# A change to a kernel

A Trainium2 kernel in Tile. Each change is traced through the code before it is run; then its result is given, and at the end why.

## The inputs

From the reference program:

~~~python
D_MODEL = 2048
BATCH = 1
SEQ = 256
DEPTH = 1
SGU_WIDTH = D_MODEL // 2
SGU_CHUNK = 128
SGU_GROUPS = 8
SGU_GROUP_DIM = SGU_WIDTH // SGU_GROUPS
HY_WIDTH = D_MODEL // 2
HY_ORDER = 2
HY_SHORT = 3
HY_EMB = 33
HY_BANDS = (HY_EMB - 1) // 2
HY_FILTER_HIDDEN = 64
HY_DIRS = 2
HY_DECAY_TARGET = 1e-2
HY_FAST_DECAY = 0.3
HY_SLOW_DECAY = 1.5
HY_FILTER_INIT_SCALE = 0.05
N_BRANCHES = 2
D_FF = 4 * D_MODEL
IN_WIDTH = 2 * SGU_WIDTH + (HY_ORDER + 1) * HY_WIDTH + N_BRANCHES * D_MODEL
N_MOD = 6
DEEPNORM_ALPHA = (2.0 * DEPTH) ** 0.25
DEEPNORM_BETA = (8.0 * DEPTH) ** -0.25
LN_EPS = 1e-5
DEPTH_2 = 2
N_MIXERS = 4
WIDTH = D_MODEL
EPS = 1e-6
CONV_WIDTH = 31
HG_HEAD_DIM = 128
HG_HEADS = WIDTH // HG_HEAD_DIM
HG_CHUNK = 64
DA_HEAD_DIM = 128
DA_HEADS = WIDTH // (2 * DA_HEAD_DIM)
DA_V_DIM = 2 * DA_HEAD_DIM
ROPE_THETA = 500000.0
ROPE_DIM = DA_HEAD_DIM // 4
Q_BLOCK = 128
FN_GROUPS = 8
FN_GROUP_DIM = WIDTH // FN_GROUPS
N_CONV = len(range(0, DEPTH_2, N_MIXERS))
def setup_inputs(seed=0):
    out = dict(first_inputs(seed))
    for name, value in second_inputs(seed + 1).items():
        if name != "x":
            out[name + "_2"] = value
    return out
def setup_inputs(seed=0):
    import zlib
    import numpy as np
    out = dict(_drawn_inputs(seed))
    spreads = {}
    factors = {'b_ada': 5.045,
     'b_in': 8.0,
     'sgu_ln_g': 8.0,
     'sgu_ln_b': 41.454,
     'sgu_b': 8.0,
     'hy_conv_b': 8.0,
     'hy_w1': 5.436,
     'hy_b1': 8.0,
     'hy_w2': 4.649,
     'hy_b2': 8.0,
     'hy_freq': 8.0,
     'hy_w3': 4.556,
     'b_o': 5.813,
     'b_m1': 8.0,
     'b_m2': 5.63,
     'conv_norm_2': 3.957,
     'conv_dw_b_2': 2.985,
     'conv_ln_g_2': 5.181,
     'conv_ln_b_2': 5.761,
     'hgrn_o_norm_2': 46.968,
     'hgrn_norm_2': 3.548,
     'hgrn_lb_fwd_2': 3.014,
     'hgrn_lb_bwd_2': 3.115}
    for name, (base, spread) in spreads.items():
        noise = np.random.default_rng([zlib.crc32(name.encode()), seed]).standard_normal(out[name].shape)
        drawn = base * np.exp(spread * noise) if base else spread * noise
        out[name] = __import__('jax').numpy.asarray(drawn.astype(out[name].dtype))
    for name, factor in factors.items():
        out[name] = (out[name] * factor).astype(out[name].dtype)
    return out
~~~

## The kernel

This version passes the check below. Parts that the changes do not touch are left out, as marked.

~~~python
import math
from collections import deque
import numpy as np
import concourse.bacc as bacc
import concourse.bass as bass
import concourse.tile as tile
from concourse import mybir
from concourse.bass_utils import run_bass_kernel_spmd
F32 = mybir.dt.float32
F32R = mybir.dt.float32r
I32 = mybir.dt.int32
U8 = mybir.dt.uint8
AF = mybir.ActivationFunctionType
OP = mybir.AluOpType
AX = mybir.AxisListType
PSUM = bass.MemoryType.PSUM
D = 2048
T = 256
# ... lines 19 to 22 left out
C2 = float(np.float32(np.floor((TWO_PI - C1) * 2 ** 21) / 2 ** 21))
C3 = float(np.float32(TWO_PI - C1 - C2))
# ... lines 25 to 36 left out
    OFF[_n] = _o
    _o += _w
NPAR = _o
BIG = [("w_ada", 96), ("w_in", 72), ("w_br", 16), ("w_o", 16), ("w_m1", 64), ("w_m2", 64),
       ("conv_in", 48), ("conv_out", 16), ("hgrn_in", 80), ("hgrn_out", 16)]
LEAD = 4
ZH = [[16 + half * 4 + p * 8 + i for p in (2, 0, 1) for i in range(4)] for half in range(2)]
def spread(main, late, skip=0):
    out = main[:skip]
    main = main[skip:]
    q = 0
    for i, s in enumerate(main):
        out.append(s)
        while q < len(late) and (i + 1) * len(late) >= (q + 1) * (len(main) - 1):
            out.append(late[q])
            q += 1
    return out + late[q:]
def conv_order():
    z = list(range(32, 48))
    return z[:ZFRONT] + spread([p * 16 + j for j in range(16) for p in (0, 1)],
                               z[ZFRONT:16 - ZTAIL]) + z[16 - ZTAIL:]
def make_plan():
    ada = [[("w_ada", v * 16 + k) for k in range(16)] for v in range(6)]
    plan = []
    main = [("w_in", m) for m in ZH[1] + list(range(8, 16)) + list(range(0, 8))]
    for j in range(LEAD):
        main += [("w_in", 40 + j), ("w_in", 56 + j)]
    for j in range(16):
        main.append(("w_br", j))
        if j + LEAD < 16:
            main += [("w_in", 40 + j + LEAD), ("w_in", 56 + j + LEAD)]
    late = ada[2] + ada[4] + ada[3] + ada[5]
    plan += spread(main[:28], late[:EARLY]) + spread(main[28:], late[EARLY:64 - REST])
    plan += spread([("w_o", j) for j in range(16)], late[64 - REST:], 2)
    main = []
    for c in range(4):
        main += [("w_m1", c * 16 + j) for j in range(16)]
        main += [("w_m2", j * 4 + c) for j in range(16)]
    plan += main
    plan += [("conv_in", m) for m in conv_order()]
    plan += [("conv_out", j) for j in range(16)]
    for j in range(16):
        plan += [("hgrn_in", p * 16 + j) for p in range(4)]
    plan += [("hgrn_in", 64 + j) for j in range(16)]
    plan += [("hgrn_out", j) for j in range(16)]
    return plan
class Kernel:
    def __init__(self, nc, tc, A, out):
        self.nc, self.tc, self.A, self.out = nc, tc, A, out
        self.side = deque()
# ... lines 87 to 89 left out
        self.nprep = 0
    def col(self, name, j=0, n=1):
        o = OFF[name] + j
        return self.par[:, o:o + n]
    def start_stream(self):
        self.plan = make_plan()
        self.pos = 0
        self.mains = 0
        self.todo = deque(p for p in self.plan if p[0] != "w_ada")
        self.todo_ada = deque(p for p in self.plan if p[0] == "w_ada")
        self.ready = deque()
        self.ready_ada = deque()
        self.prepped = deque()
        self.first = deque()
        for k in range(16):
            self.first.extend([("w_ada", 16 + k), ("w_ada", k), ("w_s", k)])
        self.arrived = deque()
        for pool in (self.wp, self.gp):
            for _ in range(NADA if pool is self.gp else NW):
                self.fetch_first(pool)
    def load(self, pool, tag, name, i):
        t = pool.tile([128, KT, 128], F32, name=tag, tag=tag)
        n = self.A[name].shape[-1] // 128
        self.nc.sync.dma_start(t[:, :n], self.A[name][i].rearrange("p (k m) -> p k m", m=128))
        return t
    def fetch(self):
        if self.todo:
            name, i = self.todo.popleft()
            self.ready.append([name, i, self.load(self.wp, "w", name, i), 0])
    def fetch_ada(self):
        if self.todo_ada:
            name, i = self.todo_ada.popleft()
            self.ready_ada.append(self.load(self.gp, "wa", name, i))
    def fetch_first(self, pool):
        if self.first:
            name, i = self.first.popleft()
            self.arrived.append((name, i, self.load(pool, "w" if pool is self.wp else "wa", name, i),
                                 pool))
        elif pool is self.wp:
# ... lines 129 to 135 left out
    def prep(self):
        e = self.ready[0]
        name, i, w, half = e
        nc = self.nc
        src = w[:, half * 8:half * 8 + 8, :]
        self.nprep += 1
        if self.xh and self.nprep % (NWH + NX) < NX:
            t = self.xh.tile([128, 2, 8, 128], F32R, name="whx", tag="whx", bufs=NX)
        else:
            t = self.hp.tile([128, 2, 8, 128], F32R, name="wh", tag="wh")
        nc.scalar.activation(t[:, 0], src, AF.Copy)
        nc.vector.tensor_tensor(t[:, 1], src, t[:, 0].bitcast(F32), op=OP.subtract)
        self.prepped.append((name, i, half, t))
        self.mains += 1
        e[3] += 1
        if half == 1:
            self.ready.popleft()
            self.fetch()
    def top_up(self, n):
        while self.mains < n and self.ready:
            self.prep()
    def take(self, name, i, half=0):
        while not self.prepped:
            self.prep()
        a, b, c, t = self.prepped.popleft()
        assert (a, b, c) == (name, i, half), (a, b, c, name, i, half)
        self.mains -= 1
        if half == 1:
            self.pos += 1
        return t
    def next_is(self, name):
        return self.pos < len(self.plan) and self.plan[self.pos][0] == name
    def add(self, gen):
        self.side.append(gen)
        return gen
    def tick(self):
        done = []
        for g in list(self.side):
            try:
                next(g)
            except StopIteration:
                done.append(g)
        for g in done:
            self.side.remove(g)
        if self.serial:
            if next(self.serial[0], "end") == "end":
                self.serial.popleft()
        self.adas()
    def adas(self):
        while self.next_is("w_ada"):
# ... lines 186 to 192 left out
    def drain(self, gen):
        while gen in self.side:
            self.tick()
    def flush(self):
        while self.side or self.serial:
# ... lines 198 to 200 left out
            self.tick()
    def a8(self, pool=None):
        return (pool or self.ap).tile([128, 2048], F32, name="a8", tag="a8")
    def acts(self, n=2, pool=None):
        ts = [self.a8(pool).rearrange("p (k t) -> p k t", t=T) for _ in range(n)]
        return [ts[k // 8][:, k % 8, :] for k in range(8 * n)]
    def acts_r(self, n=2, pool=None):
        ts = [(pool or self.ap).tile([128, 8, T], F32R, name="a8", tag="a8", bufs=NA if pool is None else 2) for _ in range(n)]
        return [t[:, k, :] for t in ts for k in range(8)]
    def split_ext(self, G, B):
# ... lines 211 to 214 left out
        hi, lo = [[self.ap.tile([128, 8, T + 2], F32R, name="a8", tag="a8") for _ in range(2)]
                  for _ in range(2)]
        for i in range(2):
            src = gb[:, :, i * 8:i * 8 + 8].rearrange("p v k -> p k v")
            nc.vector.tensor_copy(hi[i][:, :, T:], src)
            nc.vector.tensor_tensor(lo[i][:, :, T:], src, hi[i][:, :, T:].bitcast(F32), op=OP.subtract)
        return [(hi[k // 8][:, k % 8, :], lo[k // 8][:, k % 8, :]) for k in range(16)]
    def split_acts(self, n=2, pool=None):
        return list(zip(self.acts_r(n, pool), self.acts_r(n, pool)))
    def split(self, src, pair, eng=None, first=None):
        nc = self.nc
        hi, lo = pair
        if first is None:
            nc.scalar.activation(hi, src, AF.Copy)
        else:
            first(hi)
        (eng or nc.vector).tensor_tensor(lo, src, hi.bitcast(F32), op=OP.subtract)
    def mmt(self):
        return self.pm.tile([128, 512], F32, name="mm", tag="mm")
    def aux(self):
        return self.px.tile([128, 512], F32, name="aux", tag="aux")
# ... lines 236 to 243 left out
    def mm8(self, out, w, acts, start=True, stop=True):
        for k in range(8):
            self.mmk(out, w, k, acts[k], start and k == 0, stop and k == 7)
    def slots(self, keys, acts, evac, group=2, hold=0, mid=None):
# ... lines 248 to 276 left out
    def one(self, key, acts, ps=None):
# ... lines 278 to 280 left out
        ps = ps[:, :acts[0][0].shape[-1]]
# ... lines 282 to 285 left out
        for half, out, acts in ((0, out0, acts0), (1, out1, acts1)):
# ... lines 287 to 296 left out
        self.nc.vector.scalar_tensor_tensor(w, w, 1.0, self.cond, op0=OP.mult, op1=OP.mult,
                                            accum_out=self.dots[:, v, k:k + 1])
# ... lines 299 to 306 left out
    def stats_start(self, which, mean=True):
# ... lines 308 to 332 left out
    def stats_sum(self, st, src, o):
# ... lines 334 to 337 left out
        for i, a in enumerate(src):
            for b in range(2):
                c = 4 * i + 2 * b + o
                self.nc.tensor.matmul(st["st"][:, c:c + 1], a[:, b * 128:b * 128 + 128],
                                      self.ones[:, 0:1], start=True, stop=True)
    def stat_fin(self, st, eps):
        return list(self.stat_steps(st, eps))[-1]
    def stat_steps(self, st, eps):
# ... lines 346 to 352 left out
        nc.vector.tensor_reduce(v[:, 0:n], st["st"][:, 0:2 * n].rearrange("p (a j) -> p a j", j=2),
                                op=OP.add, axis=AX.X)
        nc.vector.tensor_scalar(v[:, 4:4 + n], v[:, 0:n], 1.0 / D, None, op0=OP.mult)
        if mean:
            nc.vector.tensor_tensor(v[:, 8:10], v[:, 4:6], v[:, 4:6], op=OP.mult)
            nc.vector.tensor_tensor(v[:, 10:12], v[:, 6:8], v[:, 8:10], op=OP.subtract)
# ... lines 359 to 370 left out
        bc = self.aux()
        for i in range(n):
            nc.tensor.matmul(bc[:, i * 128:i * 128 + 128], self.ones, dg[:, i, :], start=True,
                             stop=True)
        yield bc
    def run(self):
        nc, tc, A = self.nc, self.tc, self.A
        import contextlib
        with contextlib.ExitStack() as es:
            cp = es.enter_context(tc.tile_pool(name="consts", bufs=1))
            self.wp = es.enter_context(tc.tile_pool(name="wp", bufs=NW))
            self.hp = es.enter_context(tc.tile_pool(name="hp", bufs=NWH))
            self.dp = es.enter_context(tc.tile_pool(name="dp", bufs=1, space=bass.MemoryType.DRAM))
            self.ap = es.enter_context(tc.tile_pool(name="ap", bufs=NA))
            self.tp = es.enter_context(tc.tile_pool(name="tp", bufs=4))
            self.pa = self.tp
            self.pm = es.enter_context(tc.tile_pool(name="pm", bufs=4, space=PSUM))
            self.px = es.enter_context(tc.tile_pool(name="px", bufs=3, space=PSUM))
            es.enter_context(tc.manual_schedule())
            self.st0 = self.px.tile([128, 512], F32, name="st", tag="st", bufs=1)
            self.par = cp.tile([128, NPAR], F32, name="par")
            self.ident = cp.tile([128, 128], F32, name="ident")
            self.ones = cp.tile([128, 128], F32, name="ones")
            nc.vector.memset(self.ones, 1.0)
# ... lines 395 to 401 left out
            with tc.tile_pool(name="gp", bufs=NADA) as self.gp:
                self.cond = self.gp.tile([128, 2048], F32, name="cond", tag="cond", bufs=1)
                with tc.tile_pool(name="pa", bufs=1) as self.pa:
# ... lines 405 to 413 left out
            with tc.tile_pool(name="ph", bufs=2) as self.ph:
                self.rp = self.ph
                self.phase_hgrn()
# ... lines 417 to 438 stand in the diff
        acc = [a[:, o:o + T] for a in acc for o in (0, T)]
        def prepare(k):
# ... lines 441 to 443 left out
                self.fetch_first(pool)
            w, pool = self.take_first("w_s", k)
# ... lines 446 to 452 stand in the diff
                                    op=OP.add)
            m1, m0 = self.mod[:, 1, k:k + 1], self.mod[:, 0, k:k + 1]
            t = self.tmp()
            nc.vector.tensor_scalar(t, x[k], m1, m0, op0=OP.mult, op1=OP.add)
            nc.scalar.activation(h[k][0], x[k], AF.Identity, bias=m0, scale=m1)
            nc.vector.tensor_tensor(h[k][1], t, h[k][0].bitcast(F32), op=OP.subtract)
# ... lines 459 to 462 left out
        for k in range(16):
            nxt = prepare(k + 1) if k < 15 else None
# ... lines 465 to 470 stand in the diff
                wt = ws[i // 6]
                mm(acc[i], wt[:, 0, i % 6, :], h[k][0], start=k == 0 and i % 2 == 0, stop=False)
# ... lines 473 to 475 left out
        for _ in filt:
# ... lines 477 to 479 left out
    def load_x(self):
        x = self.acts()
# ... lines 482 to 484 left out
    def load_half(self, x, k):
        self.nc.scalar.dma_start(self._pair(x, k), self.A["xt"][:, k * 256:k * 256 + 2048])
    def _pair(self, acts, k):
        a = acts[k]
        return bass.AP(tensor=a.tensor, offset=a.offset, ap=[a.ap[0], [1, 2048]])
    def lower_bounds(self):
# ... lines 491 to 494 left out
        tab = self.par[:, o:o + 64].rearrange("p (d r j) -> p d r j", d=2, r=2)
# ... lines 496 to 498 left out
        tt = nc.vector.tensor_tensor
        tt(v(0), t0, t1, op=OP.max)
        tt(v(1), t0, v(0), op=OP.subtract)
        tt(v(2), t1, v(0), op=OP.subtract)
        nc.scalar.activation(v(1), v(1), AF.Exp)
        nc.scalar.activation(v(2), v(2), AF.Exp)
        tt(v(3), v(1), v(2), op=OP.add)
        nc.vector.reciprocal(v(4), v(3))
        tt(v(1), v(1), v(4), op=OP.mult)
        tt(v(2), v(2), v(4), op=OP.mult)
        tt(v(3), v(1), v(2), op=OP.add)
        tt(v(6), v(3), v(1), op=OP.subtract)
        nc.vector.tensor_scalar(v(7), v(6), -1.0, 1.0, op0=OP.mult, op1=OP.add)
    def filters(self):
        nc, A = self.nc, self.A
# ... lines 514 to 531 stand in the diff
            nc.tensor.matmul(ps[:P, :T], lhs, hid, start=True, stop=True)
            a = self.tmp(512)[:P, :]
            arg, kk = a[:, 0:256], a[:, 256:512]
            nc.vector.tensor_scalar(arg, ps[:P, :T], fe[:P, 448 + o:449 + o], fe[:P, 450:451],
                                    op0=OP.add, op1=OP.mult)
            nc.vector.tensor_scalar(kk, arg, 1.0 / TWO_PI, None, op0=OP.mult)
            nc.vector.tensor_scalar(kk, kk, MAGIC, None, op0=OP.add)
            nc.vector.tensor_scalar(kk, kk, MAGIC, None, op0=OP.subtract)
            yield
            for c in (C1, C2, C3):
                nc.vector.scalar_tensor_tensor(arg, kk, -c, arg, op0=OP.mult, op1=OP.add)
# ... lines 543 to 546 left out
            else:
                hid = fe[:, 451:963].rearrange("p (d c) -> p d c", d=2)
                nc.gpsimd.memset(hid, 0.0)
# ... lines 550 to 557 stand in the diff
        for half, n in ((1, 0), (1, 1), (0, 0), (0, 1)):
            hsd = self.a8().rearrange("p (d b c) -> p d b c", d=2, b=2)
            o = n * 1024 + half * 512
            for b in range(2):
                s = slice(b * 128, b * 128 + 128)
                for q in range(2):
                    ps = self.aux()
# ... lines 565 to 568 left out
                    c = half * 512 + q * T
                    tt(f.rearrange("p (d c) -> p d c", d=2), ps.rearrange("p (d c) -> p d c", d=2),
                       win[:, b, None, c:c + T].to_broadcast([128, 2, T]), op=OP.mult)
                    for d in range(2):
                        c = slice(q * T, q * T + T)
                        nc.gpsimd.tensor_tensor(hsd[:, d, b, c], f[:, 0:T], f[:, T:512],
                                                op=OP.subtract if d else OP.add)
                        if b == 0 and d == 0:
# ... lines 577 to 600 stand in the diff
        wt, b2 = [self.pa.tile([128, 8, 128], F32, name="yy", tag="yy", bufs=2) for _ in range(2)]
        nc.sync.dma_start(wt, self.A["sgwt"].rearrange("p (g q) -> p g q", g=8))
        s = self.A["sgu_b"]
        nc.sync.dma_start(b2, bass.AP(tensor=s.tensor, offset=s.offset, ap=[[0, 128], [128, 8], [1, 128]]))
        self.sgwt, self.sgb2 = wt, b2
        for _ in range(8):
            yield
        for g4 in range(2):
            ps = self.aux()
            nc.tensor.matmul(ps, self.ones, wt[:, g4 * 4:g4 * 4 + 4, :].rearrange("p g q -> p (g q)"),
                             start=True, stop=True)
            for g in range(g4 * 4, g4 * 4 + 4):
                nc.vector.scalar_tensor_tensor(
                    b2[:, g, :], ps[:, (g % 4) * 128:(g % 4) * 128 + 128],
                    self.col("sgu_ln_b", g), b2[:, g, :], op0=OP.mult, op1=OP.add)
            yield
    def phase_a1(self):
        nc, tc = self.nc, self.tc
        tt, stt, ts = nc.vector.tensor_tensor, nc.vector.scalar_tensor_tensor, nc.vector.tensor_scalar
# ... lines 620 to 623 left out
        for i in range(2):
            z = self.pa.tile([128, 258], F32, name=f"zb{i}")
            nc.gpsimd.memset(z[:, 0:1], 0.0)
            nc.gpsimd.memset(z[:, 257:258], 0.0)
            zb.append(z)
        cnt = [0]
        def ev_h(m, vx, ps, zz=None):
            part, j = divmod(m, 8)
            z = zz
            if z is None:
                z = zb[cnt[0] % 2]
                cnt[0] += 1
            nc.scalar.activation(z[:, 1:257], ps, AF.Identity, bias=self.col("b_in", 16 + m))
            dst = x2[:, j, :] if part == 2 else self.tmp()
            nc.scalar.activation(dst, ps, AF.Identity, bias=self.col("hy_conv_b", m),
                                 scale=self.col("hyw1", m))
            stt(dst, z[:, 0:256], self.col("hyw0", m), dst, op0=OP.mult, op1=OP.add)
            stt(dst, z[:, 2:258], self.col("hyw2", m), dst, op0=OP.mult, op1=OP.add)
            if part == 2:
# ... lines 643 to 648 stand in the diff
                                        self.ident)
                i = j % 4
                nc.scalar.activation(vx[:, part, :, i * 128:(i + 1) * 128],
                                     pt[:, :T].rearrange("p (b c) -> p b c", b=2), AF.Copy)
            self.add(g())
        def hyena(half, vx):
            vt, xt = vx[:, 0], vx[:, 1]
            def load_k(n):
# ... lines 657 to 673 stand in the diff
                        for b in range(2):
# ... lines 675 to 681 stand in the diff
                    tt(t2, us, ks, op=OP.mult)
# ... lines 683 to 689 stand in the diff
                if n == 0:
                    K = load_k(1)
                yield
                if n == 0:
                    for b in range(2):
                        ps = self.aux()
                        s = slice(b * 128, b * 128 + 128)
                        q = 0
                        for f in range(2):
                            for r in range(2):
                                nc.tensor.matmul(ps, self.dft[:, 4 + 2 * r + f, s], Y[f][:, r, :],
# ... lines 701 to 705 left out
                else:
                    if half == 0:
                        yb.extend(self.split_acts(1))
                    for i in range(4):
                        ps = self.aux()
                        s = slice(i * 128, i * 128 + 128)
                        q = 0
                        for f in range(2):
                            for r in range(2):
                                nc.tensor.matmul(ps[:, :T], Y[f][:, r, s], self.dft[:, 4 + 2 * r + f, :],
                                                 start=q == 0, stop=q == 3)
                                q += 1
                        j = half * 4 + i
# ... lines 719 to 724 left out
        vx = vx_tile()
        zz = self.a8()[:, :7 * 258].rearrange("p (i t) -> p i t", t=258)
        nc.gpsimd.memset(zz[:, :, 0:1], 0.0)
        nc.gpsimd.memset(zz[:, :, 257:258], 0.0)
        def ev0():
            for i, ps in enumerate(self.z0):
                ev_h(ZH[0][i] - 16, vx, ps, zz[:, i, :] if i < 7 else None)
                if i % 2:
                    yield
        e0 = self.add(ev0())
        hy0 = None
        vx1 = None
        self.top_up(NWH - 1 + (NX if self.xh else 0))
        self.lower_bounds()
        for i, m in enumerate(ZH[1]):
            ps = self.one(("w_in", m), h, self.aux() if i < 2 else None)
            if hy0 is None and e0 not in self.side:
                hy0 = self.add(hyena(0, vx))
            if vx1 is None:
                vx1 = vx_tile()
            ev_h(m - 16, vx1, ps)
        hy1 = self.add(hyena(1, vx1))
        vn = self.a8().rearrange("p (b c) -> p b c", b=2)
        bst = self.tp.tile([128, 256], F32, name="sa10", tag="sa10", bufs=1)[:, 0:96].rearrange(
            "p (b j s) -> p b j s", b=2, j=8)
        def ev_v(j, ps):
            t = self.tmp()
            nc.scalar.activation(t, ps, AF.Gelu, bias=self.col("b_in", 8 + j))
            def g():
                yield
                pt = self.aux()
# ... lines 756 to 758 left out
                nc.scalar.activation(vn[:, :, j * 128:(j + 1) * 128],
                                     pt[:, :T].rearrange("p (b c) -> p b c", b=2), AF.Copy)
                for b in range(2):
                    nc.vector.bn_stats(bst[:, b, j, :], pt[:, b * 128:b * 128 + 128])
                if j == 7:
                    yield
                    mv = self.pa.tile([128, 2, 4], F32, name="mv")
# ... lines 766 to 769 left out
                    yield
                    for b in range(2):
                        ts(vn[:, b, :], vn[:, b, :], mv[:, b, 0:1], mv[:, b, 3:4],
                           op0=OP.subtract, op1=OP.mult)
            self.add(g())
        self.slots([("w_in", 8 + j) for j in range(8)], h, ev_v, group=1)
        self.drain(hy0)
        self.drain(hy1)
        sb = self.add(self.sgu_bias())
        ug = self.a8().rearrange("p (g t) -> p g t", t=T)
        def ev_u(j, ps):
            nc.scalar.activation(ug[:, j, :], ps, AF.Gelu, bias=self.col("b_in", j))
        self.slots([("w_in", j) for j in range(8)], h, ev_u, group=1)
        ua = self.split_acts(1)
        def sgu():
            for g in range(8):
                ps = self.aux()
# ... lines 787 to 797 left out
        self.drain(sb)
        sg = self.add(sgu())
        gts = {}
        def gates(j):
            gts[j] = self.tmp(512).rearrange("p (a t) -> p a t", a=2)
            for a in range(2):
                ps = self.one(("w_in", 40 + a * 16 + j), h)
                nc.scalar.activation(gts[j][:, a, :], ps, AF.Sigmoid,
                                     bias=self.col("b_in", 40 + a * 16 + j))
        for j in range(LEAD):
            gates(j)
        self.drain(sg)
        mix = self.acts()
        for j in range(16):
            pb = self.mmt()
# ... lines 813 to 819 left out
            else:
                if j + LEAD == 16:
                    ma = self.split_acts()
# ... lines 823 to 833 left out
    def phase_a2(self):
        nc = self.nc
        tt, stt, ts = nc.vector.tensor_tensor, nc.vector.scalar_tensor_tensor, nc.vector.tensor_scalar
# ... lines 837 to 857 left out
        self.slots([("w_o", j) for j in range(16)], ma, ev_o, group=1)
# ... lines 859 to 864 left out
        nc.scalar.activation(t, x, AF.Copy, scale=g)
# ... lines 866 to 868 left out
        tt = self.nc.vector.tensor_tensor
# ... lines 870 to 873 left out
    def phase_ff(self):
        nc = self.nc
        tt, stt, ts = nc.vector.tensor_tensor, nc.vector.scalar_tensor_tensor, nc.vector.tensor_scalar
# ... lines 877 to 908 left out
        for c in range(4):
# ... lines 910 to 928 left out
            if c == 0:
                self.slots([("w_m1", j) for j in range(16)], h, ev1, hold=2, mid=mid())
                self.drain(res[0])
            else:
                self.slots([("w_m1", c * 16 + j) for j in range(16)], h, ev1, group=1)
            self.drain(last[0])
# ... lines 935 to 937 left out
        self.drain(last[0])
        self.st = st
        self.hx = hx
    def phase_conv(self):
        nc = self.nc
        tt, stt, ts = nc.vector.tensor_tensor, nc.vector.scalar_tensor_tensor, nc.vector.tensor_scalar
# ... lines 944 to 984 left out
        self.drain(norm[0])
# ... lines 986 to 1008 left out
        at = {}
# ... lines 1010 to 1024 left out
                at[j] = self.pc.tile([128, 256], F32, name="at", tag="at", bufs=2)
# ... lines 1026 to 1038 left out
        def dw(j):
# ... lines 1040 to 1044 left out
            late = j >= 16 - NLAST
# ... lines 1046 to 1108 left out
        order = conv_order()[ZFRONT:]
# ... lines 1110 to 1137 left out
    def phase_hgrn(self):
        nc = self.nc
        tt, stt, ts = nc.vector.tensor_tensor, nc.vector.scalar_tensor_tensor, nc.vector.tensor_scalar
# ... lines 1141 to 1150 left out
        def tl(shape, tag, bufs=2):
# ... lines 1152 to 1160 left out
        def head(j, u):
            q, af, ab, iv = u
            L, M = self.lb[:, 6, :], self.lb[:, 7, :]
            K = tl([128, 2, 256], "K")
# ... lines 1165 to 1180 left out
            kd = self.tmp()
# ... lines 1182 to 1185 left out
            def gather(m):
                a = K[:]
                src = bass.AP(tensor=a.tensor, offset=a.offset,
# ... lines 1189 to 1206 left out
            for lv in range(8):
                m = 1 << lv
                nb = 256 // m
                ps = self.aux()
                if lv < 7:
                    def comb(t, b0=0, n=nb // 2):
                        a = t[:]
                        return bass.AP(tensor=a.tensor, offset=a.offset + b0,
                                       ap=[a.ap[0], [2 * m, n], [256 + m, 2], [1, m]])
                    kc, qc = comb(K), comb(Q)
# ... lines 1217 to 1224 left out
                    ksc = bass.AP(tensor=a.tensor, offset=a.offset + 1,
                                  ap=[a.ap[0], [2, nb // 2], [nb - 1, 2], [0, m]])
                    qsc = bass.AP(tensor=a.tensor, offset=a.offset + nb + 1,
# ... lines 1228 to 1232 left out
                    if lv < 6:
                        Tn = tl([128, 3, nb // 2], f"T{lv + 1}", 1)
# ... lines 1235 to 1238 left out
                else:
                    nc.tensor.matmul(ps[:, 0:128], K[:, 0, 0:128], Q[:, 1, 128:256], start=True,
                                     stop=True)
                    nc.tensor.matmul(ps[:, 128:256], K[:, 1, 128:256], Q[:, 0, 0:128], start=True,
                                     stop=True)
                    act(offd, ps[:, :T].rearrange("p (b c) -> p b c", b=2), AF.Copy)
                    yield
            po = self.aux()
            for b in range(2):
                s = slice(b * 128, b * 128 + 128)
                for sb in range(2):
                    nc.tensor.matmul(po[:, s], Am[:, sb, s], v[:, sb, :], start=sb == 0, stop=sb == 1)
            ss = tl([128, 6], "ss")
            junk = tl([128, 128], "junk", 1)
# ... lines 1253 to 1257 left out
            on = tl([128, 256], "on", 1)
            for b in range(2):
                s = slice(b * 128, b * 128 + 128)
                act(on[:, s], po[:, s], AF.Copy, scale=ss[:, 4 + b:5 + b])
            yield
            pt = self.aux()
# ... lines 1264 to 1266 left out
            act(o[j], pt[:, :T], AF.Copy, scale=self.col("o_norm"))
# ... lines 1268 to 1270 left out
        self.slots(keys, h, ev, hold=1)
        oa = self.split_acts()
        def evz(j, ps):
            t = self.tmp()
            tt(t, ps, rs(), op=OP.mult)
            def rest():
                act(t, t, AF.Silu)
# ... lines 1278 to 1281 left out
        self.flush()
        def evo(j, ps):
            t = self.tmp()
            tt(t, ps, x[j], op=OP.add)
            nc.sync.dma_start(self.out[j], t)
        self.slots([("hgrn_out", j) for j in range(16)], oa, evo)
NW = 3
NWH = 4
NADA = 2
NA = 10
NPOOL = 15
NLAST = 2
NPLAST = 5
NPT = 4
NX = 2
NPE = 12
PRE = 2
EARLY = 30
REST = 0
NVP = 5
NSTEP = 6
ZFRONT = 4
ZTAIL = 6
HOLD = 1
def slots_of(w):
    K, N = w.shape
    q = K // 2048
    return np.ascontiguousarray(w.reshape(q, 16, 128, N // 128, 128).transpose(3, 0, 2, 1, 4)
                                ).reshape(N // 128 * q, 128, 2048)
def shape_constants():
    t = np.arange(256)
    f = np.arange(256)
    ang = 2.0 * np.pi * ((t[:, None] * f[None, :]) % 512) / 512.0
    C = np.cos(ang)
# ... lines 1316 to 1323 stand in the diff
    iS[0] = nyq / 512.0
# ... lines 1325 to 1332 stand in the diff
    bands = np.linspace(1e-4, 15, 16, dtype=np.float32)[None, :]
    arg = (bands * om).astype(np.float32).astype(np.float64)
# ... lines 1335 to 1342 stand in the diff
        m = 1 << lv
# ... lines 1344 to 1350 stand in the diff
    a = {}
    a["w_ada"] = np.ascontiguousarray(I["w_ada"][0].T).reshape(96, 128, 2048)
    a["w_in"] = slots_of(I["w_in"][0])
    a["w_s"] = np.ascontiguousarray(I["w_in"][0].reshape(16, 128, 72, 128)[:, :, ZH[0]]
                                    ).reshape(16, 128, 1536)
    wa = I["w_branch_a"][0].reshape(8, 128, 16, 128)
    wb = I["w_branch_b"][0].reshape(8, 128, 16, 128)
    a["w_br"] = np.ascontiguousarray(np.concatenate([wa, wb], 0).transpose(2, 1, 0, 3)).reshape(16, 128, 2048)
    a["w_o"] = slots_of(I["w_o"][0])
# ... lines 1360 to 1365 left out
    src = {
# ... lines 1367 to 1375 left out
        "o_norm": I["hgrn_o_norm_2"][0],
    }
    a["conv_dw"] = np.ascontiguousarray(I["conv_dw_2"][0].reshape(496, 128).T)
# ... lines 1379 to 1386 stand in the diff
    for o in (0, 64):
        hyp[:64, 320 + o:384 + o] = I["hy_w2"][0]
        hyp[o:o + 64, 448] = I["hy_b1"][0]
# ... lines 1390 to 1392 left out
    a["hy_w3"] = np.concatenate([I["hy_w3"][0][:, :2048], I["hy_w3"][0][:, 2048:]], axis=0)
    a["c"] = I["c"]
    a["hy_skip"] = np.ascontiguousarray(I["hy_skip"][0].reshape(1, 2048))
    a["sgwt"] = np.ascontiguousarray(I["sgu_w"][0].transpose(2, 0, 1)).reshape(128, 1024)
    a["sgu_b"] = np.ascontiguousarray(I["sgu_b"][0].reshape(1, 1024))
    a["xt"] = np.ascontiguousarray(I["x"][0].T.reshape(16, 128, 256).transpose(1, 0, 2)).reshape(128, 4096)
    nc = bacc.Bacc("TRN2", target_bir_lowering=False, num_devices=1)
    A = {}
    for k, v in a.items():
        A[k] = nc.dram_tensor(k, list(v.shape), mybir.dt.from_np(v.dtype), kind="ExternalInput").ap()
    out = nc.dram_tensor("out", [16, 128, 256], F32, kind="ExternalOutput").ap()
    with tile.TileContext(nc) as tc:
        Kernel(nc, tc, A, out).run()
# ... lines 1406 to 1409 left out
    return np.ascontiguousarray(o.reshape(2048, 256).T).reshape(1, 256, 2048)
~~~

## The check

Each version is built for the chip and then run in the instruction-level simulator with its race detector on. The run must end, and the outputs must be finite and agree with the reference within bounds. A version can fail by a data race, a semaphore race, a deadlock, NaN or inf, wrong values, a read of memory that it has not written, or a refusal by the build. The simulator fills memory that was never written with NaN and refuses most reads of bytes that still belong to an earlier tile. Tile gives a tile its slot at its first write; tiles of one tag take their slots in the order in which the code first writes them, while other ready work may be reordered; a deadlock over slots is found when the kernel is built. The race detector takes semaphore waits and drains, with what follows from them, as order. Queue order serves between TensorE's matmuls and transposes, except in the row-tile case below; on another engine it does not order a compute instruction's write after an earlier compute instruction's read, whatever the distance. It also counts as data races, when nothing orders them, two engines on one PSUM bank and 32-partition quadrant, reads included; two matmuls from different row tiles of one tiling mode into one bank and quadrant; and two Pool instructions in which different Q7 cores both read or both write the same 16 partitions, the cores being counted from each operand's start partition. A wait on an engine's compute instruction covers its earlier compute instructions. Most reads of SBUF or PSUM bytes last written under another tensor's name are refused, padding included.

## Change 1, to the kernel above

~~~diff
--- before.py
+++ after.py
@@ -417,22 +417,27 @@
             assert self.pos == len(self.plan)
     def phase_0(self):
         nc, A = self.nc, self.A
-        s = A["c"]
-        nc.sync.dma_start(self.cond, bass.AP(tensor=s.tensor, offset=s.offset, ap=[[0, 128], [1, 2048]]))
-        nc.scalar.dma_start(self.par, A["par"])
-        self.start_stream()
+        x = self.acts()
+        h = self.split_acts()
+        c = h[0][1][0:1, 0:1].bitcast(F32)
+        c = bass.AP(tensor=c.tensor, offset=c.offset, ap=[c.ap[0], [1, 2048]])
+        nc.sync.dma_start(c, A["c"])
         filt = self.filters()
         next(filt)
-        nc.scalar.activation(self.cond, self.cond, AF.Silu)
-        x = self.acts()
+        nc.scalar.dma_start(self.par, A["par"])
         self.load_half(x, 0)
+        self.start_stream()
+        next(filt)
+        for i in range(4):
+            ps = self.aux() if i < 3 else self.mmt()
+            nc.tensor.matmul(ps, self.ones[0:1, :], c[:, i * 512:i * 512 + 512], start=True, stop=True)
+            nc.scalar.activation(self.cond[:, i * 512:i * 512 + 512], ps, AF.Silu)
         zb = self.col("hy_conv_b", 0, 24)
         zt = self.tmp()[:, 0:24]
         nc.gpsimd.tensor_tensor(zt, self.col("b_in", 16, 24), self.col("hyw1", 0, 24), op=OP.mult)
         nc.gpsimd.tensor_tensor(zb, zb, zt, op=OP.add)
         for v in (1, 4):
             nc.gpsimd.tensor_scalar(self.bada[:, v, :], self.bada[:, v, :], 1.0, None, op0=OP.add)
-        h = self.split_acts()
         for _ in range(PRE):
             next(filt)
         acc = [self.mmt() for _ in range(4)] + [self.aux(), self.st0]
@@ -446,7 +451,7 @@
             ws = [self.hp.tile([128, 2, 8, 128], F32R, name="wh", tag="wh") for _ in range(2)]
             for i in range(2):
                 nc.scalar.activation(ws[i][:, 0, :6], w[:, i * 6:i * 6 + 6, :], AF.Copy)
-                (nc.gpsimd if i else nc.vector).tensor_tensor(
+                nc.gpsimd.tensor_tensor(
                     ws[i][:, 1, :6], w[:, i * 6:i * 6 + 6, :], ws[i][:, 0, :6].bitcast(F32),
                     op=OP.subtract)
             nc.vector.tensor_tensor(self.mod[:, 0:2, k], self.dots[:, 0:2, k], self.bada[:, 0:2, k],
@@ -465,6 +470,8 @@
             if k == 3:
                 self.load_half(x, 8)
                 nc.scalar.dma_start(self.ident, A["ident"])
+            if k == 14:
+                nc.scalar.dma_start(self.dft[:, 4:8], A["dft"][:, 1024:].rearrange("p (r c) -> p r c", r=4))
             for i in range(12):
                 if i % 4 == 0:
                     next(filt, None)
@@ -514,18 +521,28 @@
         tt = nc.vector.tensor_tensor
         fe = self.pa.tile([128, 8, 128], F32, name="yy", tag="yy", bufs=2).rearrange("p a b -> p (a b)")
         nc.scalar.dma_start(fe[:, 0:451], A["hyp"])
+        decay = self.pa.tile([128, 8, 128], F32, name="yy", tag="yy", bufs=2).rearrange(
+            "p a b -> p (a b)")[0:1, :]
+        nc.scalar.dma_start(decay, A["decay"])
+        yield
         w3 = self.a8()
         nc.scalar.dma_start(w3, A["hy_w3"])
         win = self.a8().rearrange("p (b c) -> p b c", b=2)
-        nc.scalar.dma_start(win, A["win"].rearrange("p (b c) -> p b c", b=2))
         skips = [self.tp.tile([128, 256], F32, name=f"sa{i}{j}", tag=f"sa{i}{j}", bufs=1)[0:1, :]
                  for i in range(2) for j in range(2)]
         for t in (self.tp.tile([128, 512], F32, name="dg", tag="dg", bufs=1), self.tmp(512)):
             skips += [t[0:1, 0:T], t[0:1, T:512]]
         for i, t in enumerate(skips):
-            nc.scalar.dma_start(t, A["hy_skip"][:, i * T:i * T + T])
-        self.dft = self.pa.tile([128, 9, 256], F32, name="dft")
+            nc.gpsimd.dma_start(t, A["hy_skip"][:, i * T:i * T + T])
+        self.dft = self.pa.tile([128, 8, 256], F32, name="dft")
+        nc.scalar.dma_start(self.dft[:, 0:4], A["dft"][:, 0:1024].rearrange("p (r c) -> p r c", r=4))
         yield
+        for b in range(2):
+            for q in range(2):
+                ps = self.aux()
+                nc.tensor.matmul(ps, fe[0:1, b * 128:b * 128 + 128], decay[:, q * 512:q * 512 + 512],
+                                 start=True, stop=True)
+                nc.scalar.activation(win[:, b, q * 512:q * 512 + 512], ps, AF.Exp, scale=-1.0)
         hid = fe[:33, 0:256]
         for lhs, P, o in ((fe[:33, 256:320], 64, 0), (fe[:64, 320:448], 128, 1)):
             ps = self.aux()
@@ -550,8 +567,6 @@
                 for r in range(2):
                     nc.scalar.activation(hid[r * 64:r * 64 + 64, r, :], arg[r * 64:r * 64 + 64, :],
                                          AF.Sin)
-            if o == 0:
-                nc.scalar.dma_start(self.dft, A["dft"].rearrange("p (r c) -> p r c", r=9))
             yield
         self.K = {}
         self.kspec = self.dp.tile([2, 128, 2560], F32, name="kspec")
@@ -577,24 +592,25 @@
                             tt(hsd[0:1, 0, 0, c], hsd[0:1, 0, 0, c], skips[o // T + q], op=OP.add)
                     yield
             kk = self.a8().rearrange("p (r f c) -> p r f c", r=2, f=2)
-            kd = self.pa.tile([128, 512], F32, name="kd", tag="kd", bufs=2)
+            ny = self.pa.tile([128, 512], F32, name="ny", tag="ny", bufs=2)[0:1, :]
             for which in range(5):
                 ps = self.aux()
+                out, to = (ps[0:1, :], ny) if which == 4 else (ps, kk[:, which // 2, which % 2, :])
                 for b in range(2):
                     r, f = divmod(which, 2)
-                    lt = (self.dft[:, 8, b * 128:b * 128 + 128] if which == 4 else
+                    lt = (self.dft[:, 2 + b, 0:1] if which == 4 else
                           self.dft[:, 2 * r + b, f * 128:f * 128 + 128])
-                    nc.tensor.matmul(ps, lt, hsd[:, which in (2, 3), b], start=b == 0, stop=b == 1)
-                nc.scalar.activation(kd if which == 4 else kk[:, r, f, :], ps, AF.Copy)
+                    nc.tensor.matmul(out, lt, hsd[:, which in (2, 3), b], start=b == 0, stop=b == 1)
+                nc.scalar.activation(to, out, AF.Copy)
                 if which < 4:
                     yield
             nc.gpsimd.memset(kk[0:1, 1, 0, :], 0.0)
             if half:
                 d = self.kspec[n]
                 nc.scalar.dma_start(d[:, 0:2048].rearrange("p (r f c) -> p r f c", r=2, f=2), kk)
-                nc.scalar.dma_start(d[:, 2048:2560], kd)
+                nc.scalar.dma_start(d[0:1, 2048:2560], ny)
             else:
-                self.K[n] = kk, kd
+                self.K[n] = kk, ny
             yield
     def sgu_bias(self):
         nc = self.nc
@@ -643,6 +659,8 @@
                 return
             def g():
                 yield
+                yield
+                yield
                 pt = self.aux()
                 for b in range(2):
                     nc.tensor.transpose(pt[:, b * 128:b * 128 + 128], dst[:, b * 128:b * 128 + 128],
@@ -657,17 +675,17 @@
                 if half == 0:
                     return self.K.pop(n)
                 kk = self.a8().rearrange("p (r f c) -> p r f c", r=2, f=2)
-                kd = self.pa.tile([128, 512], F32, name="kd", tag="kd", bufs=2)
+                ny = self.pa.tile([128, 512], F32, name="ny", tag="ny", bufs=2)[0:1, :]
                 d = self.kspec[n]
                 nc.sync.dma_start(kk, d[:, 0:2048].rearrange("p (r f c) -> p r f c", r=2, f=2))
-                nc.sync.dma_start(kd, d[:, 2048:2560])
-                return kk, kd
+                nc.sync.dma_start(ny, d[0:1, 2048:2560])
+                return kk, ny
             K = load_k(0)
             yield
             yield
             for n in range(2):
                 Y = []
-                kk, kd0 = K
+                kk, ny = K
                 for f in range(2):
                     ur, us = self.aux(), self.aux()
                     for ps, r in ((ur, 0), (us, 2)):
@@ -675,7 +693,6 @@
                             nc.tensor.matmul(ps, self.dft[:, r + b, f * 128:f * 128 + 128],
                                              vt[:, b, :], start=b == 0, stop=b == 1)
                     kr, ks = kk[:, 0, f, :], kk[:, 1, f, :]
-                    kd = kd0 if f == 0 else kr
                     y = self.pa.tile([128, 2, 512], F32, name="yy", tag="yy", bufs=2)
                     t1, t2, t3, t4 = [self.tmp(512) for _ in range(4)]
                     tt(t1, ur, kr, op=OP.mult)
@@ -683,7 +700,9 @@
                     nc.gpsimd.tensor_tensor(y[:, 0, :], t1, t2, op=OP.subtract)
                     yield
                     tt(t3, ur, ks, op=OP.mult)
-                    tt(t4, us, kd, op=OP.mult)
+                    tt(t4, us, kr, op=OP.mult)
+                    if f == 0:
+                        tt(t4[0:1, :], us[0:1, :], ny, op=OP.mult)
                     nc.gpsimd.tensor_tensor(y[:, 1, :], t3, t4, op=OP.add)
                     Y.append(y)
                     yield
@@ -1316,8 +1335,6 @@
     S = np.sin(ang)
     nyq = np.where(t % 2 == 0, 1.0, -1.0)
     S[:, 0] = nyq
-    C2_ = C.copy()
-    C2_[:, 0] = nyq
     iC = np.cos(ang).T * (2.0 / 512)
     iC[0] /= 2
     iS = np.sin(ang).T * (2.0 / 512)
@@ -1325,8 +1342,7 @@
     rows = []
     for m in (C, S, iC, iS):
         rows += [m[:128], m[128:]]
-    rows.append(np.concatenate([C2_[:128, :128], C2_[128:, :128]], axis=1))
-    dft = np.stack(rows, 1).astype(np.float32).reshape(128, 9 * 256)
+    dft = np.stack(rows, 1).astype(np.float32).reshape(128, 8 * 256)
     L = 256
     tl = np.linspace(0.0, 1.0, L, dtype=np.float32)[:, None]
     om = (np.float32(2.0 * math.pi) * np.arange(L, dtype=np.float32)[:, None] / np.float32(L)).astype(np.float32)
@@ -1335,8 +1351,6 @@
     feats = np.concatenate([tl, np.cos(arg), -np.sin(arg)], axis=-1).astype(np.float32)
     lo, hi = math.log(1e-2) / 1.5, math.log(1e-2) / 0.3
     deltas = np.abs(np.linspace(lo, hi, 1024, dtype=np.float32))
-    win = np.exp((-tl * deltas).astype(np.float32).astype(np.float64)).astype(np.float32)
-    win = np.ascontiguousarray(win.reshape(2, 128, 1024).transpose(1, 0, 2)).reshape(128, 2048)
     i = np.arange(128)
     masks = []
     for lv in range(7):
@@ -1344,7 +1358,7 @@
         mk = ((i[:, None] // (2 * m)) == (i[None, :] // (2 * m))) & ((i[:, None] // m) != (i[None, :] // m))
         masks.append(mk)
     masks = np.stack(masks, 1).astype(np.int32).reshape(128, 7 * 128)
-    return dft, feats, win, masks
+    return dft, feats, deltas.reshape(1, 1024), masks
 def kernel(**I):
     I = {k: np.asarray(v) for k, v in I.items()}
     f = np.float32
@@ -1379,8 +1393,8 @@
     a["par"] = np.ascontiguousarray(
         np.concatenate([src[n].reshape(w, 128).T for n, w in VECS], axis=1))
     a["ident"] = np.eye(128, dtype=f)
-    dft, feats, win, masks = shape_constants()
-    a["dft"], a["win"], a["masks"] = dft, win, masks
+    dft, feats, a["decay"], masks = shape_constants()
+    a["dft"], a["masks"] = dft, masks
     hyp = np.zeros((128, 451), f)
     hyp[:33, 0:256] = feats.T
     hyp[:33, 256:320] = I["hy_w1"][0]
~~~

### Trace

**Step 1. Hunks in order.**
- phase_0: `x`, `h` (six `a8` tiles) are made first. `c` is a flat view of row 0 of `h[0][1]`'s tile, filled by a sync DMA. `cond` is built by four matmuls (three `aux`, one `mm`) plus Silu. `par`, `x` and the stream move.
- prepare: both lo subtractions go to gpsimd.
- k == 14: `dft[:, 4:8]` is loaded on the scalar queue.
- filters: a second `yy` tile `decay`; an added yield; `win` from matmul plus Exp; skips on the gpsimd queue; `dft` 8 rows instead of 9.
- Spectra: `kd` [128,512] becomes `ny`, row 0 only; `kspec` uses row 0 of its last 512 columns.
- `ev_h`'s `g()`: one yield becomes three.
- hyena: `t4` from `kr`, then row 0 rewritten from `ny`.
- Host: `dft` 2048 wide, `decay` [1,1024], no `win`.

**Step 2. Is `c` legal and written in time?**
`h[0][1][0:1, 0:1].bitcast(F32)` starts at column 0 of a [128,8,256] tile, so [1,2048] covers exactly 8·256 words of partition 0. An SBUF access running off its row would hit other data; this one ends at the row's end. The handle of an AP carries its dtype, so the bitcast's tensor is F32 and the sync DMA does not cast. That matters, since the Trainium skill's DMA page says a float32r destination always casts, and casts are for GpSimd only. The DMA precedes the matmuls in code, and `ones` is memset in `run` before. K=1, M=128, N=512: one bank each. The later overwrite of `h[0][1]` by vector at k=0 is a tracked write after the PE reads.

**Step 3. `cond` banks.**
i=0,1,2 take the three `aux`, i=3 an `mm`. `acc` then needs four `mm`, one `aux` and `st0`; the fourth `mm` waits for Silu 3, which depends only on earlier work. Silu writes columns 0–511, 512–1023, 1024–1535, 1536–2047, all of `cond`. The product 1·c is the old broadcast.

**Step 4. Moved loads.**
`par` is now issued after `next(filt)`; that first segment touches only `hyp` and `decay`. The first printed reads of `par` are `zb` and `zt`, later. `load_half(x, 0)` follows `x = self.acts()`.

**Step 5. gpsimd subtraction.**
Operands `w`, `ws[i][:, 0]`, `ws[i][:, 1]` are SBUF tiles starting at partition 0, so core k keeps its own 16 partitions. No PSUM operand appears.

**Step 6. filters, yields and `a8` slots.**
First next: fe, decay. Second: w3, skips, `dft[:, 0:4]`. The added yield is matched by the added `next(filt)`, so PRE and the loop resume at the old places. `a8`: x 2, h 4, w3 1, win 1 make 8 of NA=10, leaving two for `hsd` and `kk`. For (0,1), `x`'s first tile, last read in `prepare(7)`, is free, so `K[0]` and `hsd` make nine; `kk` takes the tenth. No cycle.

**Step 7. `decay` and `win`.**
`yy` has two slots: fe and decay. hyena's `y` tiles come after `for _ in filt`, when both are finished. `hyp[:33, 0:256] = feats.T` puts `tl` in row 0, so the matmul gives tl[t]·delta[c], and Exp with scale -1 is the old window. For b,q in 0..1 the four writes cover [128,2,1024]. Each bank is whole: 512 fp32. Four `aux` rotate as Exp releases them.

**Step 8. `dft` split.**
Rows are C0,C1,S0,S1,iC0,iC1,iS0,iS1. Filters read `2*r+b` (0..3), loaded before the yield. Hyena forward reads r+b up to 3, and inverse 4..7, issued at k=14 before phase_a1. `A["dft"][:, 1024:]` is 1024 = 4·256 columns. The one-row shrink lowers space.

**Step 9. `ny`.**
`S[:, 0] = nyq`, so `dft[:, 2+b, 0:1]` is the alternating column for block b. With which=4, `hsd[:, 0, b]` is the sum, as before. Output [1,512] goes in `ps[0:1, :]`, and the activation reads only that row. `kk[:, which // 2, ...]` is evaluated only for which<4. Row 0 is written to `kspec` and the same row read back. In hyena, old `kd` differed from `kr` only in row 0, because `C2_` differed from C only in column 0. `t4[0:1, :]` is rewritten on vector after the full write, before gpsimd reads `t4`. It has one PSUM input, `us`.

**Step 10. Does three yields let hyena read `vx` early?**
Let ev0 emit i=10,11 in tick N. Their g's run first in N+1 and transpose in N+4. hy0 is added after N+1 at the earliest; its third next, N+4, reads `vt`, after those g's in side order. For hy1, added right after the last `ev_h`, both first run at t1: g transposes at t4, while hyena's matmuls come at t3. That looks early.

**Step 11. Correction to the alarm in step 10.**
`ZH` runs parts (2,0,1); the last four are part 1, which is `xt = vx[:, 1]`. The t3 matmuls read `vt = vx[:, 0]`, last made at i=7, four `one` calls before. Yields at t3, t4, t5, t6 precede the inverse of n=0, the first place left for `xt`; t4 is earlier. Lines 701–705 are left out, but they come after the printed yield.

**Step 12. Slots of `tmp` under the longer wait.**
In ev0, i=4..7 and 8..11 make eight `dst` tiles, two a tick. Their first transposes now come after all eight are emitted; formerly six were out. If the tag had fewer slots, an ACT write could wait on a transpose that stands behind PE matmuls needing later ACT work. The definition of `tmp` is left out, as are the ticks inside `one`. No printed line shows a shortage, but this stays open.

**Step 13. Weighing.**
Every new read has a tracked writer, and the transforms stay equal. The riskiest new access is hy1's use of `vx1` against the delayed g; `vt, xt = vx[:, 0], vx[:, 1]` with the part order closes it. The remaining doubt is a slot deadlock on `tmp`, then the dtype of `c`'s view. The forecast is a pass.

Verdict before the run: it passes the check (chance of passing: 69 in 100).

### Result

The version deadlocked.

~~~text
DeadlockException: Deadlock detected!
Tile aux_1657 (needed by I-1658, InstMatmult from kernel.py::666) is waiting for a slot of tag 'aux' (without tag= or offset=, a tile's tag is its name) of pool 'px' (bufs=3); all of that tag's slots are held by aux_1618, aux_1622, aux_1653.
Tile t256_1577 (needed by I-1578, InstActivation from kernel.py::654) is waiting for a slot of tag 't256' (without tag= or offset=, a tile's tag is its name) of pool 'tp' (bufs=4); all of that tag's slots are held by t256_1493, t256_1535, t256_1540, t256_1572.
Tile wa_1582 (needed by I-1583, InstDMACopy from kernel.py::113) is waiting for a slot of tag 'wa' (without tag= or offset=, a tile's tag is its name) of pool 'gp' (bufs=2); all of that tag's slots are held by wa_1413, wa_1498.
If the tiles on a line above must be live at the same time, raise bufs= for their tag or give some of them another tag.
  line 1418, in kernel: with tile.TileContext(nc) as tc:
~~~

## Trying a fix

Step 12 names it. `t256_1577` is the eighth `dst` of `ev0`, written at line 654; `t256_1493` is the fourth, held until `aux_1657`. The evacuations freeing `aux_1618`, `aux_1622`, `aux_1653` queue behind that blocked write. First-half `g()` needs its single wait back; the second may keep three.

~~~diff
--- before.py
+++ after.py
@@ -660,6 +660,7 @@
             def g():
                 yield
-                yield
-                yield
+                if vx is vx1:
+                    yield
+                    yield
                 pt = self.aux()
                 for b in range(2):
~~~

First-half transposes return to the order that passed: each pair's evacuations are emitted before the next pair of `dst` writes. Second-half tiles arrive one per `one`, likely two ticks apart, so about three of four `t256` slots are live. `vx1` is assigned before any tick resumes `g()`. What remains is a left-out `t256` user beside `hyena`, or a later fault this deadlock hid; a pass is likely. Chance of passing: 80 in 100.

The patched version was refused by the build.

~~~text
DOES NOT COMPILE: [INTERNAL_ERROR] [NCC_INLA001] Unhandled exception with message: === BIR verification failed ===
Reason: Instruction output is consumed by FP32r matmult I-233 but is not rounded to FP32r
Instruction: I-104
Opcode: DMACopy
Instruction Source: (DMACopy: I-104)Source Kernel "kernel:"File "kernel.py",line 424
Output index: 0
Argument AP:
Access Pattern: [[2048,1],[1,2048]]
Offset: 0
Memory Location: {a8_102}@SB<0,79840>(128x8192)#Internal DebugInfo: <a8_102||[128, 8, 256]>
[cut]
~~~

### A second try, on top of the first

The first try's deadlock is gone: the build gets past slot allocation and now shows a fault that the deadlock hid. DMACopy I-104, the sync load of `A["c"]`, writes [1,2048] at offset 0 of `a8_102`, a [128, 8, 256] tile. `c = h[0][1][0:1, 0:1].bitcast(F32)` put it in an F32R tile, which matmult I-233 consumes as FP32r; I-233 is likely a lo product of `h`. The bitcast changes the view, but the DMA does not round. The message is cut after that. The later rounded overwrite did not satisfy the verifier. A repair can hold the vector in a plain F32 tile. `x[8]` starts one of 2048 columns, idle until `load_half(x, 8)` at `k == 3`, and adds no space.

~~~diff
--- before.py
+++ after.py
@@ -420,5 +420,5 @@
         x = self.acts()
         h = self.split_acts()
-        c = h[0][1][0:1, 0:1].bitcast(F32)
+        c = x[8][0:1, 0:1]
         c = bass.AP(tensor=c.tensor, offset=c.offset, ap=[c.ap[0], [1, 2048]])
         nc.sync.dma_start(c, A["c"])
~~~

No printed line of the change then writes unrounded data into an F32R tile. `x[8]` through `x[15]` fill exactly 2048 F32 columns, and the load at `k == 3` is a tracked overwrite that waits for the four matmuls. The `a8` tile count stays the same; only the second `x` tile is written earlier and the first lo tile later. The remaining risk is a further fault behind this refusal. Chance of passing: 83 in 100.

The patched version passed the check.

The run confirms both patched places together under the check; it ran on no chip. Reading `t256_1577` as the eighth `dst` of `ev0` rests on id order, and the tick spacing in the second half on left-out lines. "before the next pair of `dst` writes" is false: with one yield, i = 4 and 5 drain after the writes of i = 8 and 9, before i = 10. The patch cures both faults and gives up the longer wait for the first half alone.

## Why change 1 failed

The rule, from the check's text, is that slots go in first-write order and a wait that closes on itself stops the build. Before the change, i = 4 and 5 were transposed and copied before i = 10 was written, so the transposes needed only two undrained `aux` banks at a time. Three yields put all those copies behind the eighth write, while four transposes had to precede it. The stream tile that the message also lists is likely a consequence.

The second fault has another rule, as the refusal puts it for this DMA: its output goes into a tile that an FP32r matmul consumes, so it must be rounded to FP32r, even though a later rounded write covers the same bytes. The F32 bitcast of `h[0][1]` changed the DMA's view and left the tile itself F32R. Before the change, the DMA of `A["c"]` filled `self.cond`, a plain F32 tile.

On a chip. The build stops while the instructions are being ordered, so no program exists and nothing reaches a chip.

The trace in hindsight. Step 12 reached the place and counted eight `dst` tiles against six correctly, then stopped: "No printed line shows a shortage, but this stays open." It made the cycle depend only on whether the tag had fewer slots. That cannot separate the versions, because six tiles already exceeded four slots in the passing code.

It did not count the four transposes that must precede the last write against the three `aux` banks, nor note that every draining copy then follows that write. `name="px", bufs=3`, the `if i % 2` yield and the `AF.Copy` after `pt` were printed; four `tmp` slots were only suggested by `name="tp", bufs=4`. Steps 10 and 11 tested the same yields only for early reads of `vx`.

Step 2 asked whether the DMA on `c` casts, and not whether the F32R tile under it may take unrounded data. Step 13 kept "the dtype of `c`'s view" as a doubt, but the fault lay in the tile beneath the view.

To carry over. When a yield delays a consumer that frees one tag by taking a slot of a second, count how many consumers must run before the last blocked producer. Compare that with the second tag's slots, noting which releases come later on the producer's own engine. When a tile is borrowed through a bitcast, check what an FP32r matmul that consumes the tile demands of every writer.
